# A change to a kernel

A Trainium2 kernel in raw Bass. Each change is traced through the code before it is run; then its result is given, and at the end why.

## The inputs

From the reference program:

~~~python
D_MODEL = 1024
BATCH = 1
SEQ = 256
DEPTH = 2
N_A_LAYERS = DEPTH // 2
N_B_LAYERS = DEPTH - N_A_LAYERS
N_DENSE_LAYERS = (DEPTH + 1) // 2
N_MOE_LAYERS = DEPTH // 2
N_META = 16
RG_BLOCK_WIDTH = 128
D_RNN = (4 * D_MODEL // 3) // RG_BLOCK_WIDTH * RG_BLOCK_WIDTH
N_RG_BLOCKS = D_RNN // RG_BLOCK_WIDTH
CONV_WIDTH = 4
RG_C = 8.0
N_HEADS = D_MODEL // 64
QK_NOPE = 64
QK_ROPE = 32
V_HEAD = 64
KV_LORA = D_MODEL // 4
Q_LORA = 3 * D_MODEL // 8
ROPE_THETA = 10000.0
Q_BLOCK = 128
D_FF = 3 * D_MODEL
N_EXPERTS = 8
TOP_K = 2
E_FF = 7 * D_MODEL // 2
RMS_EPS = 1e-6
kernel_name = "yoco_rglru_mla_moe_hybrid"
~~~

The reference program's inputs, by name, type and shape:

~~~text
x: float32 [1, 256, 1024]
meta_tokens: float32 [16, 1024]
a_pre_norm: float32 [1, 1024]
a_w_in: float32 [1, 1024, 2560]
a_conv_w: float32 [1, 4, 1280]
a_conv_b: float32 [1, 1280]
a_gate_a_w: float32 [1, 10, 128, 128]
a_gate_a_b: float32 [1, 1280]
a_gate_x_w: float32 [1, 10, 128, 128]
a_gate_x_b: float32 [1, 1280]
a_lambda: float32 [1, 1280]
a_w_out: float32 [1, 1280, 1024]
a_post_norm: float32 [1, 1024]
kv_norm: float32 [1024]
kv_w_dkv: float32 [1024, 288]
kv_latent_norm: float32 [256]
kv_w_ukv: float32 [256, 2048]
b_pre_norm: float32 [1, 1024]
b_w_dq: float32 [1, 1024, 384]
b_q_norm: float32 [1, 384]
b_w_uq: float32 [1, 384, 1536]
b_w_o: float32 [1, 1024, 1024]
b_post_norm: float32 [1, 1024]
f_pre_norm: float32 [1, 1024]
f_w_gate_up: float32 [1, 1024, 6144]
f_w_down: float32 [1, 3072, 1024]
f_post_norm: float32 [1, 1024]
m_pre_norm: float32 [1, 1024]
m_router_w: float32 [1, 1024, 8]
m_router_b: float32 [1, 8]
m_w_gate_up: float32 [1, 8, 1024, 7168]
m_w_down: float32 [1, 8, 3584, 1024]
m_post_norm: float32 [1, 1024]
~~~

## The kernel

This version passes the check below. Parts that the changes do not touch are left out, as marked.

~~~python
from contextlib import ExitStack
import numpy as np
import concourse.bass as bass
from concourse import mybir
ALU = mybir.AluOpType
ACT = mybir.ActivationFunctionType
F32 = mybir.dt.float32
F32R = mybir.dt.float32r
I32 = mybir.dt.int32
AX_X = mybir.AxisListType.X
P = 128
D = 1024
KD = D // P
META, SEQ = 16, 256
T = META + SEQ
TB = [(0, 128), (128, 128), (256, 16)]
# ... lines 17 to 21 left out
QK = NOPE + ROPE
# ... lines 23 to 26 left out
NE, TOPK = 8, 2
EF = 3584
NT = 512
# ... lines 30 to 33 left out
RAW, SPLIT = 6, 3
# ... lines 35 to 72 left out
    for half in range(2):
# ... lines 74 to 79 left out
    for half in range(2):
# ... lines 81 to 132 left out
def yoco_kernel(nc, w, params, consts, gain_rows, x_tok, out):
    with ExitStack() as ctx:
        def sb(name, shape, dt=F32, stack=None):
            return (stack or ctx).enter_context(nc.sbuf_tensor(name, shape, dt))
        def sem(name):
            return ctx.enter_context(nc.semaphore(name))
# ... lines 139 to 143 left out
        small = sb("small", [P, 256])
        banks = [ctx.enter_context(nc.psum_tensor(f"bank{i}", [P, 512], F32)) for i in range(8)]
        def pr(name, c=None):
            a, b = PARAM[name]
            return par[:, a:b] if c is None else par[:, a + c:a + c + 1]
# ... lines 149 to 151 left out
        ident, ones, eps = cn("ident"), cn("ones"), pr("eps")
# ... lines 153 to 160 left out
        with ExitStack() as ph:
            x_in = sb("x_in", [P, 3, D], stack=ph)
# ... lines 163 to 175 left out
        with ExitStack() as ph:
# ... lines 177 to 186 left out
            v_tok = sb("v_tok", [P, 3, D], stack=ph)
            qT = sb("qT", [QK, 4, T], stack=ph)
            rope_a = sb("rope_a", [P, T], stack=ph)
            pT = sb("pT", [P, 2, 432], stack=ph)
        s_sb = mix.rearrange("p k n -> p (k n)")[:, 0:3 * 656].rearrange("p (h n) -> p h n", h=3)
        body.close()
        k_temp, rope_b = qT[:, 0, :], cq[:, 0, :]
# ... lines 194 to 201 stand in the diff
        eh_lo = sb("eh_lo", [P, KE, P], F32R)
        e_silu = sb("e_silu", [P, NT])
        e_h = sb("e_h", [P, 2, NT])
        y_exp = sb("y_exp", [P, D])
        sel = sb("sel", [P, 3, P], F32R)
        selT = sb("selT", [P, 3, P])
        grow = sb("grow", [P, D])
        rbias = sb("rbias", [P, NE])
        gw = sb("gw", [P, KD, NE])
# ... lines 211 to 217 stand in the diff
        pe_done = sem("pe_done")
        emptied = {"A": sem("emptied_by_act"), "V": sem("emptied_by_dve")}
        dve_step = sem("dve_step")
        sq_ready, root_taken, norm_f32, act_hi, act_lo, res_scaled, res_done = (
            sem("sq_ready"), sem("root_taken"), sem("norm_f32"), sem("act_hi"), sem("act_lo"), sem("res_scaled"),
            sem("res_done"))
        conv_done, xc_hi_done, xc_lo_done = sem("conv_done"), sem("xc_hi_done"), sem("xc_lo_done")
        lam_abs, lam_exp = sem("lam_abs"), sem("lam_exp")
        loga_ready, a_ready, root_in, root_done, scan_done = (
            sem("loga_ready"), sem("a_ready"), sem("root_in"), sem("root_done"), sem("scan_done"))
        gated, gelu_done = sem("gated"), sem("gelu_done")
        z_f32, z_hi, z_lo = sem("z_f32"), sem("z_hi"), sem("z_lo")
        fhi_done, flo_done = sem("fhi_done"), sem("flo_done")
# ... lines 231 to 238 stand in the diff
            sem("sel_done"), sem("x_hi_done"), sem("x_lo_done"), sem("selT_done"), sem("gate_done"))
# ... lines 240 to 246 stand in the diff
            sem("fin_sum"), sem("fin_std"), sem("fin_done"), sem("out_written"))
        c8 = small[:, 0:RB]
        lt = [small[:, 16 * k + 16:16 * k + 16 + RB] for k in range(6)]
        smax, nbias, rsum, rcp = (small[:, 112 + 16 * k:112 + 16 * k + 9] for k in range(4))
        mss, mrs = small[:, 192:195], small[:, 208:211]
        def rows(a):
# ... lines 253 to 257 left out
        def source(name, j):
            return {
# ... lines 260 to 269 left out
                "ukv": lambda: w_ukv[:, :, D * j:D * j + D],
# ... lines 271 to 278 left out
        step = {}
        block = ctx.enter_context(nc.Block())
        @block.tensor
        def _(pe):
            count = [0]
            def mark(ins, *keys):
                ins.then_inc(pe_done, 1)
                count[0] += 1
                for key in keys:
                    step[key] = count[0]
            def bank_of(name, j):
# ... lines 290 to 292 left out
                return banks[n % BANKS]
# ... lines 294 to 426 left out
            for g in range(4):
                wc = chunk("uq", g)
                for i, (name, m) in enumerate((("qn", 2 * g), ("qn", 2 * g + 1), ("qro", g), ("qsw", g))):
                    columns_tile(name, m, wc, P * i, (cq_hi, cq_lo), KQ, P, *([("chunk", CH[("uq", g)])] if i == 3 else []))
                for h in range(4 * g, 4 * g + 4):
# ... lines 432 to 435 left out
                    for b, (t0, n) in enumerate(TB):
                        ps = bank_of("s", (h, b))
                        mark(nc.tensor.matmul(ps[0:n, 0:SC[b][1]], qT[:, h % 4, t0:t0 + n], kT[:, h, 0:SC[b][1]],
# ... lines 439 to 457 left out
            for half in range(2):
                pe.wait_ge(res_done, RES["bo"] + 4 * half + 4)
                for b, (t0, n) in enumerate(TB):
                    for c in range(4):
                        last = nc.tensor.transpose(banks[2 * b + half][0:n, P * c:P * c + P],
                                                   hT[:, 4 * half + c, t0:t0 + n], ident)
                    mark(last, ("h_tok", b, half))
            pe.wait_ge(gw_done, 1)
            for b, (t0, n) in enumerate(TB):
                for k in range(KD):
                    last = nc.tensor.matmul(banks[6][0:n, NE * b:NE * b + NE], hT[:, k, t0:t0 + n], gw[:, k, :],
                                            start=(k == 0), stop=(k == KD - 1))
            mark(last, "logits")
            pe.wait_ge(assigned, 1)
            a = rt[:, 0, :]
            for b in range(3):
                for bb in range(b + 1):
                    last = nc.tensor.matmul(banks[7][:, NE * b:NE * b + NE], cn("tri") if bb == b else ones,
                                            a[:, NE * bb:NE * bb + NE], start=(bb == 0), stop=(bb == b))
            for bb in range(3):
                last = nc.tensor.matmul(banks[7][:, 3 * NE:4 * NE], ones, a[:, NE * bb:NE * bb + NE],
# ... lines 479 to 495 stand in the diff
            def expert(it):
                def emark(ins, *keys):
                    mark(ins, *(("e",) + key for key in keys))
                def echunk(c):
                    pe.wait_ge(lo_done, it * EC + (NC0 + c + 1))
                    s = (NC0 + c) % SPLIT
                    k = 4 if c < 4 * UT else 2
                    return [x[s][:].rearrange("p (k n) -> p k n", k=k) for x in (w_hi, w_lo)]
                pe.wait_ge(x_hi_done, it + 1)
                pe.wait_ge(x_lo_done, it + 1)
                def turn(j):
# ... lines 507 to 522 stand in the diff
                            c = 4 * j + 2 * g + kh
                            wc = echunk(c)
                            for k in range(4):
                                kk = 4 * kh + k
# ... lines 527 to 536 stand in the diff
                                                    start=(b == 0), stop=(b == 2))
                        emark(last, ("gate",))
                    if d == 3:
                        turn(UT - 1)
                    if d == 5:
                        pe.wait_ge(eh_lo_done, (it + 1) * UT)
                        for b in range(3):
                            last = nc.tensor.transpose(banks[6][:, P * b:P * b + P], sel[:, b, :].bitcast(F32), ident)
                        emark(last, ("selT",))
# ... lines 546 to 552 stand in the diff
                            ff = 2 * d + f
# ... lines 554 to 573 stand in the diff
            at(eng, "tile", TN[(name, j)])
# ... lines 575 to 580 stand in the diff
        def slot_free_in_loop(eng, it, c):
            if c >= SPLIT:
                at_expert(eng, it, "chunk", c - SPLIT)
            else:
                eng.wait_ge(pe_done, it * step["per_expert"] + (step[("e", "chunk", EC + c - SPLIT)] - step["per_expert"]))
        @block.sync
        def _(sp):
            sp.dma_start(con[:], consts).then_inc(in_const, 16)
            for b, (t0, n) in enumerate(TB):
                sp.dma_start(x_in[0:n, b, :], x_tok[t0:t0 + n, :]).then_inc(in_x, 16)
            sp.dma_start(par[:], params).then_inc(in_par, 16)
            for n, (name, j, cols) in enumerate(PLAN):
                if n >= RAW:
                    sp.wait_ge(lo_done, n - RAW + 1)
                src = source(name, j)
                sp.dma_start(raw[n % RAW][:, 0:cols].rearrange("p (k n) -> p k n", k=src.shape[1]), src)\
                    .then_inc(landed[n % RAW], 16)
            def expert_loads(it, e, chunks=EC):
                up = w["m_w_gate_up"][0, bass.ds(e, 1)].rearrange("a (k p) n -> p (a k) n", p=P)
                dn = w["m_w_down"][0, bass.ds(e, 1)].rearrange("a (k p) n -> p (a k) n", p=P)
                for c in range(chunks):
                    slot = (NC0 + c) % RAW
                    sp.wait_ge(lo_done, it * EC + (NC0 + c - RAW + 1))
                    if c < 4 * UT:
                        j, g, kh = c // 4, c // 2 % 2, c % 2
                        src = up[:, 4 * kh:4 * kh + 4, EF * g + NT * j:EF * g + NT * j + NT]
                    else:
                        f = 2 * (c - 4 * UT)
                        src = dn[:, f:f + 2, :]
                    sp.dma_start(raw[slot][:].rearrange("p (k n) -> p k n", k=src.shape[1]), src)\
                        .then_inc(landed[slot], 16)
            with sp.Fori(0, NE) as e:
                expert_loads(e, e)
            sp.wait_ge(rounds_ready, 1)
            rounds = sp.value_load(rounds_i[0:1, 0:1], min_val=1, max_val=3)
            with sp.If(rounds > 1):
                with sp.Fori(1, rounds) as r:
# ... lines 618 to 626 stand in the diff
        def _(pool):
            pool.wait_ge(krope_done, 1)
            at(pool, "tile", TN[("cq", KQ - 1)])
# ... lines 630 to 652 stand in the diff
            def ahead(n):
                while issued[0] <= min(n, NC0 - 1):
                    c = issued[0]
                    name, j, cols = PLAN[c]
                    act.wait_ge(landed[c % RAW], 16 * (c // RAW + 1))
                    slot_free(act, c)
                    src, dst = raw[c % RAW][:, 0:cols], w_hi[c % SPLIT]
                    dst = dst[:, 0:cols] if name not in ("dkr", "uq") else dst[:, :]
                    for d, s in pieces(name, source(name, j).shape[1], src, dst):
                        last = nc.scalar.copy(d, s)
                    last.then_inc(hi_done, 1)
                    issued[0] += 1
            def empty(name, j, dst, func=ACT.Copy, rows=None, **kw):
# ... lines 666 to 668 left out
            def empty_squared(name, m, dst, square):
                ps = at_tile(act, name, m)
                nc.scalar.activation(dst, ps[:, 0:T], ACT.Copy)
                nc.scalar.activation(square, ps[:, 0:T], ACT.Square).then_inc(emptied["A"], 1)
            def squares(after, n):
                for k in range(KD):
                    act.wait_ge(after, n + k + 1)
                    nc.scalar.activation(sq[:, k, :], hT[:, k, :], ACT.Square).then_inc(sq_ready, 1)
            def root(name):
                i, kn = NORM[name], NORMS[NORM[name]][1]
                at(act, "sum", name)
                nc.scalar.activation(rstd[:, i % 2, :], banks[6 + i % 2][:, 0:T], ACT.Sqrt, bias=eps,
                                     scale=1.0 / (kn * P)).then_inc(root_taken, 1)
            def rounded(name, dst, src, kn):
                for k in range(kn):
                    act.wait_ge(norm_f32, NORMED[name] + k + 1)
                    nc.scalar.copy(dst[:, k, 0:T], src[:, k, :]).then_inc(act_hi, 1)
# ... lines 686 to 692 left out
            nc.scalar.activation(lt[2], lt[1], ACT.Exp, scale=-1.0).then_inc(lam_exp, 1)
            for j in range(RB // 2):
# ... lines 695 to 697 left out
                for m in range(2 * j - 2, 2 * j) if j else ():
                    act.wait_ge(conv_done, m + 1)
                    nc.scalar.copy(xc_hi[:, m, :], xc[:, m, :]).then_inc(xc_hi_done, 1)
            for m in (RB - 2, RB - 1):
                act.wait_ge(conv_done, m + 1)
                nc.scalar.copy(xc_hi[:, m, :], xc[:, m, :]).then_inc(xc_hi_done, 1)
# ... lines 704 to 711 left out
            for half in range(2):
# ... lines 713 to 720 left out
                nc.scalar.activation(th, th, ACT.Sqrt, scale=-1.0).then_inc(root_done, 1)
# ... lines 722 to 740 left out
            def f_round(m):
                act.wait_ge(emptied["V"], EMPTIED[TN[("f_u", m)]])
                nc.scalar.copy(hid_hi[:, m, :], f_h[:, m % 4, :]).then_inc(fhi_done, 1)
# ... lines 744 to 777 left out
            for half in range(2):
                ahead(CH[("ukv", half)] + 2)
                for m in range(4 * half, 4 * half + 4):
                    ps = at_tile(act, "kn", m)
                    nc.scalar.copy(kT[0:NOPE, 2 * m, :], ps[0:NOPE, 0:T])
                    nc.scalar.copy(kT[0:NOPE, 2 * m + 1, :], ps[NOPE:P, 0:T]).then_inc(emptied["A"], 1)
                for b, (t0, n) in enumerate(TB):
                    empty("v", (b, half), v_tok[0:n, b, 512 * half:512 * half + 512], rows=slice(0, n))
            for h in range(HEADS + LAG + 2):
                if h < HEADS:
                    if h % 4 == 0:
                        g = h // 4
                        ahead(CH[("uq", g)] + 2)
                        for m in (2 * g, 2 * g + 1):
                            ps = at_tile(act, "qn", m)
                            i = 2 * (m % 2)
                            nc.scalar.copy(qT[0:NOPE, i, :], ps[0:NOPE, 0:T])
                            nc.scalar.copy(qT[0:NOPE, i + 1, :], ps[NOPE:P, 0:T]).then_inc(emptied["A"], 1)
                    act.wait_ge(max_done, h + 1)
                    for b, (t0, n) in enumerate(TB):
                        c, kn = SC[b]
                        i = 3 * (h % 3) + b
                        last = nc.scalar.activation(s_sb[0:n, h % 3, c:c + kn], s_sb[0:n, h % 3, c:c + kn], ACT.Exp,
                                                    bias=nbias[0:n, i:i + 1], scale=QK ** -0.5,
                                                    accum_out=rsum[0:n, i:i + 1])
                    last.then_inc(exp_done, 1)
                if LAG <= h < HEADS + LAG:
                    t = h - LAG
                    ps = at_tile(act, "pt", t)
                    if t >= 2:
                        at(act, "tile", TN[("o", t - 2)])
                    nc.scalar.copy(pT[:, t % 2, 0:416], ps[:, 0:416])
                    nc.scalar.copy(pT[0:META, t % 2, 416:432], ps[0:META, 416:432]).then_inc(emptied["A"], 1)
# ... lines 811 to 814 left out
                if h >= LAG + 3 and h % 2:
                    k = (h - LAG - 3) // 2
                    act.wait_ge(emptied["A"], EMPTIED[TN[("o", 2 * k + 1)]])
                    nc.scalar.copy(u_hi[:, k, :], sq[:, k, :]).then_inc(act_hi, 1)
# ... lines 819 to 821 left out
                    empty_squared("b_out", m, mix[:, m, :], sq[:, m, :])
            def split(it, c, free):
                slot = (NC0 + c) % RAW
                act.wait_ge(landed[slot], it * (16 * EC // RAW) + 16 * ((NC0 + c) // RAW + 1))
                free()
                nc.scalar.copy(w_hi[(NC0 + c) % SPLIT][:], raw[slot][:]).then_inc(hi_done, 1)
# ... lines 828 to 859 stand in the diff
            def expert(it):
                for c in range(EC):
                    split(it, c + 2, lambda: slot_free_in_loop(act, it, c + 2))
                    if c % 4 == 0 and 1 <= c // 4 <= UT:
                        j = c // 4 - 1
# ... lines 865 to 871 stand in the diff
                        nc.scalar.copy(eh_hi[:, 4 * j:4 * j + 4, :],
                                       banks[6][:, :].rearrange("p (f n) -> p f n", f=4)).then_inc(eh_hi_done, 1)
                    if c == 4 * UT + 6:
                        at_expert(act, it, "selT")
# ... lines 876 to 882 stand in the diff
                for n in range(2):
                    nc.scalar.activation(y_exp[:, NT * n:NT * n + NT], banks[4 + n][:, :], ACT.Copy,
                                         scale=cur[:, 6:7]).then_inc(y_done, 1)
# ... lines 886 to 895 stand in the diff
            act.wait_ge(fin_std, 1)
            nc.scalar.activation(mrs, mss, ACT.Sqrt, bias=eps, scale=1.0 / D).then_inc(fin_std, 1)
        @block.vector
        def _(dve):
            issued = [0]
            steps = [0]
            def link(ins):
                ins.then_inc(dve_step, 1)
                steps[0] += 1
                dve.wait_ge(dve_step, steps[0])
            def ahead(n):
                while issued[0] <= min(n, NC0 - 1):
# ... lines 908 to 912 left out
                    src, hi, lo = raw[c % RAW][:, 0:cols], w_hi[c % SPLIT][:], w_lo[c % SPLIT][:]
                    if not full:
                        hi, lo = hi[:, 0:cols], lo[:, 0:cols]
                    for (d, s), (h, _) in zip(pieces(name, k, src, lo), pieces(name, k, src, hi.bitcast(F32))):
                        last = nc.vector.tensor_tensor(d, s, h, ALU.subtract)
# ... lines 918 to 924 left out
            def scaled(dst, src, gain, k, r):
                return nc.vector.scalar_tensor_tensor(out=dst[:, k, :], in0=src[:, k, :], scalar=pr(gain, k),
                                                      in1=r, op0=ALU.mult, op1=ALU.mult)
            def normalise(parts, r):
                blocks = [(p, k) for p in parts for k in range(p[6])]
                for i in range(len(blocks) + 2):
                    if i < len(blocks):
                        (name, lo, hi, dst, src, gain, _), k = blocks[i]
                        scaled(dst, src, gain, k, r).then_inc(norm_f32, 1)
                    if i >= 2:
                        (name, lo, hi, dst, src, gain, _), k = blocks[i - 2]
                        dve.wait_ge(act_hi, PART[name] + k + 1)
                        nc.vector.tensor_tensor(lo[:, k, 0:T], dst[:, k, :], hi[:, k, 0:T].bitcast(F32),
                                                ALU.subtract).then_inc(act_lo, 1)
# ... lines 939 to 957 left out
            nc.vector.tensor_tensor(lt[1], pr("lam"), lt[0], ALU.max).then_inc(lam_abs, 1)
# ... lines 959 to 976 left out
            def conv(m):
# ... lines 978 to 980 left out
                for k in range(1, CONV):
                    ins = nc.vector.scalar_tensor_tensor(out=xc[:, m, :], in0=xr_gy[:, m, k:k + T],
# ... lines 983 to 1002 left out
            for half in range(2):
                hs = slice(half * HB, half * HB + HB)
                dve.wait_ge(emptied["A"], EMPTIED[TN[("i", half * HB + HB - 1)]])
                nc.vector.tensor_tensor(r_la[:, hs, :], r_la[:, hs, :], c8[:, hs, None].to_broadcast([P, HB, T]),
                                        ALU.mult).then_inc(loga_ready, 1)
                nc.vector.tensor_tensor(ig[:, hs, :], ig[:, hs, :], xc[:, hs, :], ALU.mult).then_inc(gated, 1)
            for half in range(2):
# ... lines 1010 to 1014 left out
                nc.vector.scalar_tensor_tensor(out=th, in0=xc[:, hs, :], scalar=1.0, in1=th, op0=ALU.add,
                                               op1=ALU.mult).then_inc(root_in, 1)
# ... lines 1017 to 1026 left out
            for half in range(2):
                hs = slice(half * HB, half * HB + HB)
                dve.wait_ge(gelu_done, half + 1)
                nc.vector.tensor_tensor(xc[:, hs, :], xc[:, hs, :], xr_gy[:, hs, 0:T], ALU.mult).then_inc(z_f32, 1)
# ... lines 1031 to 1070 left out
            ins = nc.vector.tensor_tensor(k_temp[NOPE:QK, :], ps[0:ROPE, 0:T], cn("sin")[0:ROPE, :], ALU.mult)
# ... lines 1072 to 1082 left out
            nc.vector.memset(banks[6][:, 0:3 * NE], 0.0).then_inc(gw_done, 1)
            nc.vector.memset(cur[:], 0.0)
            dve.wait_ge(krope_copied, 1)
            for h in range(HEADS + LAG + 3):
                if h < HEADS:
                    if h % 4 == 0:
# ... lines 1089 to 1094 left out
                        nc.vector.tensor_tensor(rope_b[:, :], ps[:, 0:T], cn("sin"), ALU.mult)\
                            .then_inc(emptied["V"], 1)
                        dve.wait_ge(emptied["V"], EMPTIED[TN[("qsw", g)]])
                        link(nc.vector.tensor_tensor(rope_a[:, :], rope_a[:, :], rope_b[:, :], ALU.add))
# ... lines 1099 to 1101 left out
                    if h >= 3:
                        at(dve, "tile", TN[("pt", h - 3)])
                    i = 3 * (h % 3)
                    for b, (t0, n) in enumerate(TB):
                        c, kn = SC[b]
                        ps = at_tile(dve, "s", (h, b))
                        nc.vector.tensor_tensor_reduce(s_sb[0:n, h % 3, c:c + kn], ps[0:n, 0:kn],
                                                       cn(f"mask{b}")[0:n, :], 1.0, -3.0e38, ALU.add, ALU.max,
                                                       smax[0:n, i + b:i + b + 1]).then_inc(emptied["V"], 1)
                    dve.wait_ge(emptied["V"], EMPTIED[TN[("s", (h, 2))]])
                    nc.vector.tensor_scalar(nbias[:, i:i + 3], smax[:, i:i + 3], -(QK ** -0.5), None, ALU.mult)\
                        .then_inc(max_done, 1)
                if 1 <= h < HEADS + 1:
# ... lines 1115 to 1118 left out
                    for b, (t0, n) in enumerate(TB):
                        c, kn = SC[b]
                        last = nc.vector.tensor_scalar(s_sb[0:n, t % 3, c:c + kn], s_sb[0:n, t % 3, c:c + kn],
                                                       rcp[0:n, i + b:i + b + 1], None, ALU.mult)
                    last.then_inc(prob_done, 1)
                if h >= LAG + 4 and h % 2 == 0:
                    k = (h - LAG - 4) // 2
                    dve.wait_ge(act_hi, PART["o"] + k + 1)
                    nc.vector.tensor_tensor(u_lo[:, k, :], sq[:, k, :], u_hi[:, k, :].bitcast(F32), ALU.subtract)\
# ... lines 1128 to 1131 left out
            def split(it, c):
                dve.wait_ge(hi_done, it * EC + (NC0 + c + 1))
                s = (NC0 + c) % SPLIT
                nc.vector.tensor_tensor(w_lo[s][:], raw[(NC0 + c) % RAW][:], w_hi[s][:].bitcast(F32), ALU.subtract)\
                    .then_inc(lo_done, 1)
            for c in range(2):
                split(0, c)
            a_, g_, lg, p_, o1, o2, pos, t_ = (rt[:, k, :] for k in range(8))
            cols = rt[:, 9, :]
            m1, i1, m2, i2, s_, t3, c_ = (cols[:, 3 * k:3 * k + 3] for k in range(7))
            def v3(x):
# ... lines 1143 to 1148 stand in the diff
            at(dve, "logits")
            link(nc.vector.tensor_tensor(v3(lg), v3(banks[6][:, 0:3 * NE]), wide(mrs), ALU.mult))
            dve.wait_ge(in_rows, 48)
            link(nc.vector.tensor_tensor(v3(lg), v3(lg), rbias[:, None, :].to_broadcast([P, 3, NE]), ALU.add))
            link(nc.vector.tensor_reduce(m1, v3(lg), AX_X, ALU.max))
            nc.vector.tensor_tensor(v3(lg), v3(lg), wide(m1), ALU.subtract).then_inc(logit_in, 1)
            dve.wait_ge(logit_exp, 1)
            link(nc.vector.tensor_reduce(s_, v3(lg), AX_X, ALU.add))
            link(nc.vector.reciprocal(s_, s_))
            link(nc.vector.tensor_tensor(v3(p_), v3(lg), wide(s_), ALU.mult))
            for m_, i_, o_ in ((m1, i1, o1), (m2, i2, o2)):
                link(nc.vector.tensor_reduce(m_, v3(p_), AX_X, ALU.max))
                link(nc.vector.tensor_tensor(v3(t_), v3(p_), wide(m_), ALU.is_equal))
                link(nc.vector.scalar_tensor_tensor(out=t_, in0=t_, scalar=-float(NE), in1=cn("expert"),
                                                    op0=ALU.mult, op1=ALU.add))
                link(nc.vector.tensor_reduce(i_, v3(t_), AX_X, ALU.min))
                link(nc.vector.tensor_scalar(i_, i_, float(NE), None, ALU.add))
                link(nc.vector.tensor_tensor(v3(o_), v3(cn("expert")), wide(i_), ALU.is_equal))
                link(nc.vector.scalar_tensor_tensor(out=p_, in0=o_, scalar=-2.0, in1=p_, op0=ALU.mult, op1=ALU.add))
            link(nc.vector.tensor_tensor(t_, o1, o2, ALU.add))
            nc.vector.tensor_tensor(v3(a_), v3(t_), wide(cn("valid")), ALU.mult).then_inc(assigned, 1)
            link(nc.vector.tensor_tensor(s_, m1, m2, ALU.add))
            link(nc.vector.reciprocal(s_, s_))
            nc.vector.tensor_tensor(m1, m1, s_, ALU.mult)
            link(nc.vector.tensor_tensor(m2, m2, s_, ALU.mult))
            nc.vector.tensor_tensor(v3(o1), v3(o1), wide(m1), ALU.mult)
            link(nc.vector.tensor_tensor(v3(o2), v3(o2), wide(m2), ALU.mult))
            link(nc.vector.tensor_tensor(g_, o1, o2, ALU.add))
            at(dve, "positions")
            link(nc.vector.scalar_tensor_tensor(out=pos, in0=banks[7][:, 0:3 * NE], scalar=1.0, in1=a_,
                                                op0=ALU.add, op1=ALU.mult))
            link(nc.vector.tensor_scalar(pos, pos, -1.0, None, ALU.add))
            def choose(e, linked):
                for b in range(3):
                    nc.vector.tensor_scalar(cur[:, b:b + 1], v3(pos)[:, b, bass.ds(e, 1)], 0.0, None, ALU.add)
                for b in range(3):
                    ins = nc.vector.tensor_scalar(cur[:, 3 + b:4 + b], v3(g_)[:, b, bass.ds(e, 1)], 0.0, None, ALU.add)
                linked(ins)
                for b in range(3):
                    ins = nc.vector.tensor_scalar(sel[:, b, :], cn("iota"), cur[:, b:b + 1], None, ALU.is_equal)
                ins.then_inc(sel_done, 1)
                for b in range(3):
                    ins = nc.vector.tensor_scalar(v3(pos)[:, b, bass.ds(e, 1)], cur[:, b:b + 1], -float(P), None,
                                                  ALU.add)
                linked(ins)
            choose(0, link)
            link(nc.vector.tensor_reduce(c_[:, 0:1], banks[7][:, 3 * NE:4 * NE], AX_X, ALU.max))
            nc.vector.tensor_scalar(c_[:, 1:2], c_[:, 0:1], float(P), 1.0, ALU.is_gt, ALU.add)
# ... lines 1197 to 1208 stand in the diff
            LINKS = 2
            def expert(it, e):
                done = [0]
                def elink(ins):
                    ins.then_inc(loop_step, 1)
                    done[0] += 1
# ... lines 1215 to 1226 stand in the diff
                        dve.wait_ge(eh_hi_done, it * UT + (j + 1))
                        nc.vector.tensor_tensor(eh_lo[:, 4 * j:4 * j + 4, :],
                                                banks[6][:, :].rearrange("p (f n) -> p f n", f=4),
                                                eh_hi[:, 4 * j:4 * j + 4, :].bitcast(F32), ALU.subtract)\
                            .then_inc(eh_lo_done, 1)
                    if c == 4 * UT + 2:
                        at_expert(dve, it, "gate")
                        nc.vector.tensor_copy(cur[:, 6:7], banks[7][:, 0:1]).then_inc(gate_done, 1)
                    if c == 4 * UT + 6:
# ... lines 1236 to 1256 stand in the diff
            for b, (t0, n) in enumerate(TB):
                link(nc.vector.scalar_tensor_tensor(out=y_acc[0:n, b, :], in0=y_acc[0:n, b, :],
                                                    scalar=mrs[0:n, b:b + 1], in1=grow[0:n, :],
                                                    op0=ALU.mult, op1=ALU.mult))
                nc.vector.tensor_tensor(y_acc[0:n, b, :], y_acc[0:n, b, :], h_tok[0:n, b, :], ALU.add)\
                    .then_inc(fin_done, 1)
_WEIGHTS = ["a_w_in", "a_gate_a_w", "a_gate_x_w", "a_w_out", "kv_w_dkv", "kv_w_ukv", "b_w_dq", "b_w_uq", "b_w_o",
            "f_w_gate_up", "f_w_down", "m_w_gate_up", "m_w_down"]
_VECTORS = {"a_pre": "a_pre_norm", "conv_b": "a_conv_b", "ga_b": "a_gate_a_b", "gx_b": "a_gate_x_b",
            "lam": "a_lambda", "a_post": "a_post_norm", "kv_norm": "kv_norm", "latent": "kv_latent_norm",
            "b_pre": "b_pre_norm", "q_norm": "b_q_norm", "b_post": "b_post_norm", "f_pre": "f_pre_norm",
            "f_post": "f_post_norm", "m_pre": "m_pre_norm"}
def shape_constants():
# ... lines 1270 to 1276 left out
    put("valid", [[float(i < n) for _, n in TB] for i in range(P)])
    put("expert", np.tile(np.arange(NE) + NE, 3)[None, :])
    for b, (t0, n) in enumerate(TB):
        width = CONST[f"mask{b}"][1] - CONST[f"mask{b}"][0]
        put(f"mask{b}", np.where(np.arange(width)[None, :] <= t0 + np.arange(P)[:, None], 0.0, -1.0e30))
    half = ROPE // 2
# ... lines 1283 to 1289 left out
def kernel(**inputs):
# ... lines 1291 to 1299 left out
    put("router_w", x["m_router_w"][0].reshape(KD, P, NE).transpose(1, 0, 2).reshape(P, KD * NE))
    put("eps", EPS)
# ... lines 1302 to 1304 left out
    arrays["gain_rows"] = np.concatenate([x["m_pre_norm"].reshape(1, -1), x["m_post_norm"].reshape(1, -1),
# ... lines 1306 to 1313 left out
~~~

## The check

Each version is built for the chip and then run in the instruction-level simulator with its race detector on. The run must end, and the outputs must be finite and agree with the reference within bounds. A version can fail by a data race, a semaphore race, a deadlock, NaN or inf, wrong values, a read of memory that it has not written, or a refusal by the build. The simulator fills memory that was never written with NaN and refuses most reads of bytes that still belong to an earlier tile.

## Change 1, to the kernel above

~~~diff
--- before.py
+++ after.py
@@ -194,8 +194,8 @@
         SC = [(0, 128), (128, 256), (384, T)]
         eh_hi = sb("eh_hi", [P, KE, P], F32R)
         h_tok = sb("h_tok", [P, 3, D])
-        u_thi = sb("u_thi", [P, 3, D], F32R)
-        u_tlo = sb("u_tlo", [P, 3, D], F32R)
+        h_thi = sb("h_thi", [P, 3, D], F32R)
+        h_tlo = sb("h_tlo", [P, 3, D], F32R)
         y_acc = sb("y_acc", [P, 3, D])
         x_hi = sb("x_hi", [P, KD, P], F32R)
         x_lo = sb("x_lo", [P, KD, P], F32R)
@@ -211,7 +211,6 @@
         rt = sb("rt", [P, 10, 3 * NE])
         cur = sb("cur", [P, 8])
         rounds_i = sb("rounds_i", [1, 1], I32)
-        m_gain = e_h[:].rearrange("p a n -> p (a n)")
         landed = [sem(f"landed{i}") for i in range(RAW)]
         hi_done, lo_done = sem("hi_done"), sem("lo_done")
         in_const, in_par, in_x, in_rows = sem("in_const"), sem("in_par"), sem("in_x"), sem("in_rows")
@@ -231,8 +230,8 @@
         krope_done, krope_copied, qrope_done = sem("krope_done"), sem("krope_copied"), sem("qrope_done")
         max_done, exp_done, prob_done = sem("max_done"), sem("exp_done"), sem("prob_done")
         gw_done, hsum_done, rstd_t = sem("gw_done"), sem("hsum_done"), sem("h_std_done")
-        u_tok_done, logit_in, logit_exp, assigned = (
-            sem("u_tok_done"), sem("logit_in"), sem("logit_exp"), sem("assigned"))
+        h_lo_done, logit_in, logit_exp, assigned = (
+            sem("h_lo_done"), sem("logit_in"), sem("logit_exp"), sem("assigned"))
         rounds_ready = sem("rounds_ready")
         h_tok_done = sem("h_tok_done")
         sel_done, x_hi_done, x_lo_done, selT_done, gate_done = (
@@ -240,7 +239,7 @@
         silu_done, eh_done, eh_hi_done, eh_lo_done = (
             sem("silu_done"), sem("eh_done"), sem("eh_hi_done"), sem("eh_lo_done"))
         y_done, added = sem("y_done"), sem("added")
-        h_scaled, u_f32_done, u_hi_done = sem("h_scaled"), sem("u_f32_done"), sem("u_hi_done")
+        h_hi_done = sem("h_hi_done")
         pads_zeroed, mrs_done = sem("pads_zeroed"), sem("mrs_done")
         loop_step = sem("loop_step")
         fin_sum, fin_std, fin_done, out_written = (
@@ -479,17 +478,22 @@
                                         start=(bb == 0), stop=(bb == 2))
             mark(last, "positions")
             pe.wait_ge(h_tok_done, 6)
-            def gather(done):
-                for part, src in enumerate((u_thi, u_tlo)):
-                    for k in range(KD):
+            def gather():
+                for b in range(3):
+                    nc.tensor.matmul(banks[7][:, 1:2], sel[:, b, :].bitcast(F32), mrs[:, b:b + 1],
+                                     start=(b == 0), stop=(b == 2))
+                for k in range(KD):
+                    for part, src in enumerate((h_thi, h_tlo)):
                         for b in range(3):
-                            last = nc.tensor.matmul(banks[2 * part + k // 4][:, P * (k % 4):P * (k % 4) + P],
+                            last = nc.tensor.matmul(banks[k // 4][:, P * (k % 4):P * (k % 4) + P],
                                                     src[:, b, P * k:P * k + P], sel[:, b, :],
-                                                    start=(b == 0), stop=(b == 2))
-                    done(last, part)
-            pe.wait_ge(u_tok_done, 3)
+                                                    start=(part == 0 and b == 0), stop=(part == 1 and b == 2))
+                return last
+            def scatter(bank, b, n):
+                return nc.tensor.matmul(bank[:, :], selT[:, b, :], y_exp[:, NT * n:NT * n + NT], start=True, stop=True)
+            pe.wait_ge(h_lo_done, 3)
             pe.wait_ge(sel_done, 1)
-            gather(lambda last, part: mark(last, ("first_x", part)))
+            mark(gather(), "first_x")
             pe.wait_ge(rounds_ready, 1)
             rounds = pe.value_load(rounds_i[0:1, 0:1], min_val=1, max_val=3)
             base = step["loop"] = count[0]
@@ -507,16 +511,12 @@
                     pe.wait_ge(eh_done, it * UT + (j + 1))
                     if j:
                         pe.wait_ge(eh_lo_done, it * UT + j)
-                    else:
-                        pe.wait_ge(added, it * 6 + 1)
                     for f in range(4):
                         last = nc.tensor.transpose(banks[6][:, P * f:P * f + P], e_h[:, j % 2, P * f:P * f + P], ident)
                     emark(last, ("turned", j))
                 for j in range(UT):
                     if j >= 2:
                         pe.wait_ge(eh_done, it * UT + (j - 1))
-                    if j == 1:
-                        pe.wait_ge(added, it * 6 + 1)
                     for g in range(2):
                         ps = banks[2 * (j % 2) + g]
                         for kh in range(2):
@@ -527,10 +527,18 @@
                                 last = product(ps[:, :], (x_hi[:, kk, :], x_lo[:, kk, :]), [x[:, k, :] for x in wc],
                                                kk == 0, kk == KD - 1)
                             emark(last, ("chunk", c), *([("up", j)] if g and kh else []))
+                            if c < 6:
+                                pe.wait_ge(selT_done, it + 1)
+                                pe.wait_ge(y_done, it * 2 + (2 if c >= 2 else 1))
+                                if c >= 3:
+                                    pe.wait_ge(added, it * 6 + (c - 1))
+                                emark(scatter(banks[(7, 4, 5)[c % 3]], c % 3, c // 3), ("scattered", c))
                     if j:
                         turn(j - 1)
                 for d in range(KE // 2):
                     wc = echunk(4 * UT + d)
+                    if d == 0:
+                        pe.wait_ge(added, it * 6 + 7)
                     if d == 1:
                         for b in range(3):
                             last = nc.tensor.matmul(banks[7][:, 0:1], sel[:, b, :].bitcast(F32), cur[:, 3 + b:4 + b],
@@ -546,7 +554,7 @@
                     if d == 9:
                         pe.wait_ge(sel_done, it + 2)
                         pe.wait_ge(eh_done, (it + 1) * UT)
-                        gather(lambda last, part: emark(last, ("x", part)))
+                        emark(gather(), ("x",))
                     pe.wait_ge(eh_lo_done, it * UT + ((2 * d + 1) // 4 + 1))
                     for n in range(2):
                         for f in range(2):
@@ -554,20 +562,16 @@
                             last = product(banks[4 + n][:, :], (eh_hi[:, ff, :], eh_lo[:, ff, :]),
                                            [x[:, f, NT * n:NT * n + NT] for x in wc], ff == 0, ff == KE - 1)
                     emark(last, ("chunk", 4 * UT + d))
-                pe.wait_ge(selT_done, it + 1)
-                for n in range(2):
-                    pe.wait_ge(y_done, it * 2 + (n + 1))
-                    if n == 0:
-                        pe.wait_ge(x_lo_done, it + 2)
-                    for b in range(3):
-                        i = 3 * n + b
-                        last = nc.tensor.matmul(banks[(6, 7, 2, 3, 4, 5)[i]][:, :], selT[:, b, :],
-                                                y_exp[:, NT * n:NT * n + NT], start=True, stop=True)
-                        emark(last, ("scattered", i))
             with pe.Fori(0, rounds) as r:
                 with pe.Fori(0, NE) as e:
                     expert(r * NE + e)
             step["per_expert"] = count[0] - base
+            last_it = rounds * NE
+            pe.wait_ge(selT_done, last_it + 1)
+            pe.wait_ge(y_done, last_it * 2 + 2)
+            pe.wait_ge(x_lo_done, last_it + 1)
+            for i in range(6):
+                mark(scatter(banks[(7, 6, 5, 4, 3, 2)[i]], i // 2, i % 2), ("last_scattered", i))
         def at(eng, *key):
             eng.wait_ge(pe_done, step[key if len(key) > 1 else key[0]])
         def at_tile(eng, name, j):
@@ -575,6 +579,8 @@
             return banks[TN[(name, j)] % BANKS]
         def at_expert(eng, it, *key):
             eng.wait_ge(pe_done, it * step["per_expert"] + step[("e",) + key])
+        def at_last(eng, rounds, i):
+            eng.wait_ge(pe_done, rounds * (NE * step["per_expert"]) + (step[("last_scattered", i)] - step["per_expert"]))
         def slot_free(eng, n):
             if n >= SPLIT:
                 at(eng, "chunk", n - SPLIT)
@@ -618,9 +624,11 @@
                     with sp.Fori(0, NE) as e:
                         expert_loads(r * NE + e, e)
             expert_loads(rounds * NE, 0, 2)
+            sp.wait_ge(fin_done, 1)
+            sp.dma_start(out[0:P - META, :], y_acc[META:P, 0, :]).then_inc(out_written, 16)
+            sp.wait_ge(fin_done, 2)
+            sp.dma_start(out[P - META:2 * P - META, :], y_acc[:, 1, :]).then_inc(out_written, 16)
             sp.wait_ge(fin_done, 3)
-            sp.dma_start(out[0:P - META, :], y_acc[META:P, 0, :]).then_inc(out_written, 16)
-            sp.dma_start(out[P - META:2 * P - META, :], y_acc[:, 1, :]).then_inc(out_written, 16)
             sp.dma_start(out[2 * P - META:SEQ, :], y_acc[0:META, 2, :]).then_inc(out_written, 16)
             sp.wait_ge(out_written, 48)
         @block.gpsimd
@@ -630,23 +638,19 @@
             nc.gpsimd.tensor_copy(kT[NOPE:QK, :, :], rope_a[NOPE:QK, None, :].to_broadcast([ROPE, HEADS, T]))\
                 .then_inc(krope_copied, 1)
             pool.wait_ge(res_done, RES["bo"] + 1)
-            pool.dma_start(m_gain, gain_rows[0:1, 0:D].to_broadcast([P, D])).then_inc(in_rows, 16)
             pool.dma_start(grow[:], gain_rows[0:1, D:2 * D].to_broadcast([P, D])).then_inc(in_rows, 16)
             pool.dma_start(rbias[:], gain_rows[0:1, 2 * D:2 * D + NE].to_broadcast([P, NE])).then_inc(in_rows, 16)
+            nc.gpsimd.memset(selT[:], 0.0).then_inc(selT_done, 1)
+            nc.gpsimd.memset(y_exp[:], 0.0).then_inc(y_done, 2)
             pool.wait_ge(res_done, RES["bo"] + KD)
-            nc.gpsimd.memset(u_thi[:, 2, :].bitcast(F32), 0.0)
-            nc.gpsimd.memset(u_tlo[:, 2, :].bitcast(F32), 0.0).then_inc(pads_zeroed, 1)
-            pool.wait_ge(in_rows, 48)
+            nc.gpsimd.memset(h_thi[:, 2, :].bitcast(F32), 0.0)
+            nc.gpsimd.memset(h_tlo[:, 2, :].bitcast(F32), 0.0).then_inc(pads_zeroed, 1)
+            nc.gpsimd.memset(y_acc[:], 0.0).then_inc(added, 1)
             for b, (t0, n) in enumerate(TB):
-                pool.wait_ge(h_scaled, b + 1)
-                nc.gpsimd.tensor_tensor(y_acc[0:n, b, :], y_acc[0:n, b, :], m_gain[0:n, :], ALU.mult)\
-                    .then_inc(u_f32_done, 1)
-            for b, (t0, n) in enumerate(TB):
-                pool.wait_ge(u_hi_done, b + 1)
-                nc.gpsimd.tensor_tensor(u_tlo[0:n, b, :], y_acc[0:n, b, :], u_thi[0:n, b, :].bitcast(F32),
-                                        ALU.subtract).then_inc(u_tok_done, 1)
-            pool.wait_ge(u_tok_done, 3)
-            nc.gpsimd.memset(y_acc[:], 0.0).then_inc(added, 1)
+                pool.wait_ge(h_tok_done, 2 * b + 2)
+                pool.wait_ge(h_hi_done, b + 1)
+                nc.gpsimd.tensor_tensor(h_tlo[0:n, b, :], h_tok[0:n, b, :], h_thi[0:n, b, :].bitcast(F32),
+                                        ALU.subtract).then_inc(h_lo_done, 1)
         @block.scalar
         def _(act):
             issued = [0]
@@ -828,32 +832,28 @@
             root("bo")
             for c in range(2):
                 split(0, c, lambda: slot_free(act, NC0 + c))
-            for half in range(2):
-                for b, (t0, n) in enumerate(TB):
+            for b, (t0, n) in enumerate(TB):
+                for half in range(2):
+                    i = 2 * b + half
                     at(act, "h_tok", b, half)
-                    nc.scalar.copy(h_tok[0:n, b, 512 * half:512 * half + 512], banks[2 * b + half][0:n, :])\
-                        .then_inc(h_tok_done, 1)
-            act.wait_ge(h_tok_done, 6)
+                    nc.scalar.activation(e_h[0:n, half, :], banks[i][0:n, :], ACT.Square,
+                                         accum_out=small[0:n, 220 + i:221 + i]).then_inc(hsum_done, 1)
+                    act.wait_ge(hsum_done, i + 1)
+            act.wait_ge(hsum_done, 7)
+            nc.scalar.activation(mrs, mss, ACT.Sqrt, bias=eps, scale=1.0 / D).then_inc(rstd_t, 1)
+            act.wait_ge(pads_zeroed, 1)
             for b, (t0, n) in enumerate(TB):
-                nc.scalar.activation(y_acc[0:n, b, :], h_tok[0:n, b, :], ACT.Square,
-                                     accum_out=mss[0:n, b:b + 1]).then_inc(hsum_done, 1)
-            act.wait_ge(hsum_done, 3)
-            nc.scalar.activation(mrs, mss, ACT.Sqrt, bias=eps, scale=1.0 / D).then_inc(rstd_t, 1)
-            act.wait_ge(mrs_done, 1)
-            for b, (t0, n) in enumerate(TB):
-                nc.scalar.activation(y_acc[0:n, b, :], h_tok[0:n, b, :], ACT.Copy, scale=mrs[0:n, b:b + 1])\
-                    .then_inc(h_scaled, 1)
+                for half in range(2):
+                    last = nc.scalar.copy(h_thi[0:n, b, 512 * half:512 * half + 512], banks[2 * b + half][0:n, :])
+                last.then_inc(h_hi_done, 1)
             act.wait_ge(logit_in, 1)
             nc.scalar.activation(rt[:, 2, :], rt[:, 2, :], ACT.Exp).then_inc(logit_exp, 1)
-            act.wait_ge(pads_zeroed, 1)
-            for b, (t0, n) in enumerate(TB):
-                act.wait_ge(u_f32_done, b + 1)
-                nc.scalar.copy(u_thi[0:n, b, :], y_acc[0:n, b, :]).then_inc(u_hi_done, 1)
             def take_x():
-                xf = x_hi[:].rearrange("p k n -> p (k n)")
-                nc.scalar.copy(xf[:, 0:512], banks[0][:, :])
-                nc.scalar.copy(xf[:, 512:1024], banks[1][:, :]).then_inc(x_hi_done, 1)
-            at(act, "first_x", 0)
+                for k in range(KD):
+                    last = nc.scalar.activation(x_hi[:, k, :], banks[k // 4][:, P * (k % 4):P * (k % 4) + P], ACT.Copy,
+                                                scale=pr("m_pre", k))
+                last.then_inc(x_hi_done, 1)
+            at(act, "first_x")
             take_x()
             act.wait_ge(rounds_ready, 1)
             rounds = act.value_load(rounds_i[0:1, 0:1], min_val=1, max_val=3)
@@ -865,7 +865,8 @@
                         at_expert(act, it, "up", j)
                         if j:
                             act.wait_ge(eh_done, it * UT + j)
-                        nc.scalar.activation(e_silu[:], banks[2 * (j % 2)][:, :], ACT.Silu).then_inc(silu_done, 1)
+                        nc.scalar.activation(e_silu[:], banks[2 * (j % 2)][:, :], ACT.Silu,
+                                             scale=cur[:, 7:8]).then_inc(silu_done, 1)
                     if c % 4 == 0 and 2 <= c // 4 <= UT + 1:
                         j = c // 4 - 2
                         at_expert(act, it, "turned", j)
@@ -876,7 +877,7 @@
                         nc.scalar.copy(selT[:], banks[6][:, 0:3 * P].rearrange("p (b n) -> p b n", b=3))\
                             .then_inc(selT_done, 1)
                     if c == 4 * UT + 10:
-                        at_expert(act, it, "x", 0)
+                        at_expert(act, it, "x")
                         take_x()
                 at_expert(act, it, "chunk", EC - 1)
                 act.wait_ge(gate_done, it + 1)
@@ -886,10 +887,10 @@
             with act.Fori(0, rounds) as r:
                 with act.Fori(0, NE) as e:
                     expert(r * NE + e)
-            act.wait_ge(added, rounds * (NE * 6) + 1)
             for b, (t0, n) in enumerate(TB):
                 for half in range(2):
                     i = 2 * b + half
+                    act.wait_ge(added, rounds * (NE * 6) + (i + 2))
                     nc.scalar.activation(e_h[0:n, half, :], y_acc[0:n, b, 512 * half:512 * half + 512],
                                          ACT.Square, accum_out=small[0:n, 220 + i:221 + i]).then_inc(fin_sum, 1)
                     act.wait_ge(fin_sum, i + 1)
@@ -1143,6 +1144,14 @@
                 return x.rearrange("p (b e) -> p b e", b=3)
             def wide(x):
                 return x[:, :, None].to_broadcast([P, 3, NE])
+            for b, (t0, n) in enumerate(TB):
+                for half in range(2):
+                    at(dve, "h_tok", b, half)
+                    nc.vector.tensor_copy(h_tok[0:n, b, 512 * half:512 * half + 512], banks[2 * b + half][0:n, :])\
+                        .then_inc(h_tok_done, 1)
+            halves = small[:, 220:226].rearrange("p (b h) -> p b h", h=2)
+            dve.wait_ge(hsum_done, 6)
+            nc.vector.tensor_reduce(mss, halves, AX_X, ALU.add).then_inc(hsum_done, 1)
             dve.wait_ge(rstd_t, 1)
             nc.vector.reciprocal(mrs, mrs).then_inc(mrs_done, 1)
             dve.wait_ge(mrs_done, 1)
@@ -1197,12 +1206,16 @@
             link(nc.vector.tensor_scalar(c_[:, 2:3], c_[:, 0:1], 2.0 * P, None, ALU.is_gt))
             link(nc.vector.tensor_tensor(c_[:, 1:2], c_[:, 1:2], c_[:, 2:3], ALU.add))
             nc.vector.tensor_copy(rounds_i[0:1, 0:1], c_[0:1, 1:2]).then_inc(rounds_ready, 1)
-            def take_x():
-                xf = x_lo[:].rearrange("p k n -> p (k n)")
-                nc.vector.tensor_copy(xf[:, 0:512], banks[2][:, :])
-                nc.vector.tensor_copy(xf[:, 512:1024], banks[3][:, :]).then_inc(x_lo_done, 1)
-            at(dve, "first_x", 1)
-            take_x()
+            def take_x(n):
+                dve.wait_ge(x_hi_done, n)
+                nc.vector.tensor_copy(cur[:, 7:8], banks[7][:, 1:2])
+                for k in range(KD):
+                    last = nc.vector.scalar_tensor_tensor(
+                        out=x_lo[:, k, :], in0=banks[k // 4][:, P * (k % 4):P * (k % 4) + P], scalar=pr("m_pre", k),
+                        in1=x_hi[:, k, :].bitcast(F32), op0=ALU.mult, op1=ALU.subtract)
+                last.then_inc(x_lo_done, 1)
+            at(dve, "first_x")
+            take_x(1)
             dve.wait_ge(added, 1)
             dve.wait_ge(rounds_ready, 1)
             rounds = dve.value_load(rounds_i[0:1, 0:1], min_val=1, max_val=3)
@@ -1215,12 +1228,18 @@
                     dve.wait_ge(loop_step, it * LINKS + done[0])
                 for c in range(EC):
                     split(it, c + 2)
+                    if 2 <= c < 8:
+                        i = c - 2
+                        at_expert(dve, it, "scattered", i)
+                        y = y_acc[:, i % 3, NT * (i // 3):NT * (i // 3) + NT]
+                        nc.vector.tensor_tensor(y, y, banks[(7, 4, 5)[i % 3]][:, :], ALU.add).then_inc(added, 1)
                     if c % 4 == 0 and 1 <= c // 4 <= UT:
                         j = c // 4 - 1
                         dve.wait_ge(silu_done, it * UT + (j + 1))
                         if j >= 2:
                             at_expert(dve, it, "turned", j - 2)
-                        nc.vector.tensor_tensor(e_h[:, j % 2, :], banks[2 * (j % 2) + 1][:, :], e_silu[:], ALU.mult)\
+                        nc.vector.scalar_tensor_tensor(out=e_h[:, j % 2, :], in0=banks[2 * (j % 2) + 1][:, :],
+                                                       scalar=cur[:, 7:8], in1=e_silu[:], op0=ALU.mult, op1=ALU.mult)\
                             .then_inc(eh_done, 1)
                     if c % 4 == 0 and 2 <= c // 4 <= UT + 1:
                         j = c // 4 - 2
@@ -1236,21 +1255,17 @@
                         at_expert(dve, it, "selT")
                         choose((e + 1) % NE, elink)
                     if c == 4 * UT + 10:
-                        at_expert(dve, it, "x", 1)
-                        take_x()
-                for n in range(2):
-                    for b in range(3):
-                        i = 3 * n + b
-                        at_expert(dve, it, "scattered", i)
-                        y = y_acc[:, b, NT * n:NT * n + NT]
-                        nc.vector.tensor_tensor(y, y, banks[(6, 7, 2, 3, 4, 5)[i]][:, :], ALU.add)\
-                            .then_inc(added, 1)
+                        at_expert(dve, it, "x")
+                        take_x(it + 2)
                 assert done[0] == LINKS
             with dve.Fori(0, rounds) as r:
                 with dve.Fori(0, NE) as e:
                     expert(r * NE + e, e)
+            for i in range(6):
+                at_last(dve, rounds, i)
+                y = y_acc[:, i // 2, NT * (i % 2):NT * (i % 2) + NT]
+                nc.vector.tensor_tensor(y, y, banks[(7, 6, 5, 4, 3, 2)[i]][:, :], ALU.add).then_inc(added, 1)
             dve.wait_ge(fin_sum, 6)
-            halves = small[:, 220:226].rearrange("p (b h) -> p b h", h=2)
             nc.vector.tensor_reduce(mss, halves, AX_X, ALU.add).then_inc(fin_std, 1)
             dve.wait_ge(fin_std, 2)
             link(nc.vector.reciprocal(mrs, mrs))
~~~

### Trace

1. Hunks in order.
- Buffers: `u_thi`/`u_tlo` become `h_thi`/`h_tlo`, same shapes. The `m_gain` view of `e_h` goes.
- Semaphores: `u_tok_done` becomes `h_lo_done`. `h_scaled`, `u_f32_done` and `u_hi_done` give way to `h_hi_done`.
- PE: `gather` adds a matmul into `banks[7][:, 1:2]` and sums hi and lo into banks 0 and 1. `scatter` is new. In the loop, scatters move to chunks 0 to 5 on banks 7, 4, 5. Six last scatters follow the loop. Two `added` waits go and others arrive.
- `at_last` is a new helper.
- Sync: output DMAs are staggered over `fin_done` 1, 2, 3.
- Pool: the `m_gain` DMA, its wait and its multiply go. Memsets of `selT` and `y_exp` come, and `h_tlo` is computed from `h_tok`.
- ACT: squares come from PSUM into `e_h` with sums in `small[:, 220..225]`. `h_thi` copies, a `take_x` with gain, and a Silu scale `cur[:, 7:8]` follow. Final squares wait per half.
- DVE: `h_tok` copies, the `mss` reduction, a new `take_x(n)`, in-loop adds at c = 2..7, a rescaled `e_h`, and six last adds.

2. Renames. `h_thi` and `h_tlo` are written by ACT and Pool, with pads of block 2 zeroed first. ACT waits `pads_zeroed` before its copies. Pool waits `h_hi_done >= b+1`, and PE waits `h_lo_done >= 3`. No printed use of an old name remains.

3. First statistics. DVE copies six halves in b-major order, so `h_tok_done` 2b+2 covers block b for Pool. ACT gives `hsum_done` 1..6, DVE waits 6 and adds one, and ACT waits 7. `mss` is reduced on all partitions, including rows 16 and up of block 2. The passing tail makes the same full-height read of `halves` after writes only to `[0:n]`; what initialises those bytes is in left-out lines. Unselected rows have sel = 0, so only a non-finite value would matter.

4. Do ACT and DVE meet in one bank here? ACT's Square and DVE's `tensor_copy` both read `banks[2b+half]` after the same `("h_tok", b, half)` mark, and nothing orders the two reads. The Trainium skill's PSUM page says two engines on one bank and quadrant collide, reads against reads included. The bytes are only read, so whether the race detector reports it is open. This stays a possible B.

5. First gather and bank 7. PE waits `h_lo_done 3` and `sel_done 1`, then writes `banks[7][:, 1:2]`. DVE raises `sel_done` inside `choose(0, link)` and only afterwards runs `tensor_reduce(c_[:, 0:1], banks[7][:, 3 * NE:4 * NE], ...)`. The columns are 1 and 24..31, in the same bank, with no wait between. That is a second bank conflict if execution arrives there.

6. Pool's removed DMA and its semaphore. Before, three DMAs incremented `in_rows`: `m_gain`, `grow` and `rbias`, which is 3 × 16 = 48. Pool waited `in_rows >= 48` before multiplying by `m_gain`. After, only `grow` and `rbias` remain, 32 in all. Pool's own wait is removed with them. Is there another waiter? In the vector block, between two hunks and unchanged, stands:
`dve.wait_ge(in_rows, 48)`
directly before `rbias` is added to the logits.

7. Could another increment supply the missing 16? The sync block is visible: `con` goes to `in_const`, `x_in` to `in_x`, `par` to `in_par`, weights to `landed`, outputs to `out_written`. None touches `in_rows`. The router weights come inside `params` (`put("router_w", ...)`), and `gw_done` is raised by DVE. Left-out ACT or DVE lines cannot be inspected. However, a fourth DMA on this semaphore in the old code would have made 64, and Pool's 48 would not have proved that `m_gain` had landed. The old count closes exactly at three DMAs. So the value stops at 32 and DVE never passes 48.

8. What follows from the stop. DVE issues neither `logit_in` nor `assigned`. ACT sits at `act.wait_ge(logit_in, 1)`. PE has issued the logits and sits at `pe.wait_ge(assigned, 1)`. Sync loads as far as slots allow and then waits on `lo_done`, which DVE no longer raises. Pool can finish. Nothing in that ring raises `in_rows`.

9. Do the waits before that point complete? PE's h_tok transposes need `res_done`, unchanged. DVE's copies need their marks. `rstd_t` comes after `hsum_done` 7, then `mrs_done` is DVE's own. `at(dve, "logits")` needs PE's matmuls, which need only `gw_done`. All of that proceeds, so DVE reaches the 48.

10. Loop counts, briefly. Pool seeds `selT_done` 1, `y_done` 2, `added` 1. At it = 0, c = 0 waits 1 and 1, met. At c = 3, `added >= 2` is met by add i = 0, which DVE does at c = 2 after splitting chunk 4. At c = 5, `added >= 4` is add i = 2. d = 0 waits 7, all six. For a middle it = 5: c = 0 needs `y_done >= 11`, which is 2 + 2·4 + 1, the first half of it = 4. On the last trip of one round, it = 7, d = 0 needs 49 = 1 + 48. After the loop `last_it` = 8 needs `selT_done` 9, `y_done` 18, `x_lo_done` 9, each reached. These counts balance.

11. `cur[:, 7:8]` is written in `take_x` ahead of the `x_lo_done` increment. PE waits for that before the up chunks, and ACT waits for `("up", j)`. Its next write, at c = 4·UT+10, follows the last `silu_done`. The scatter onto bank 7 also follows that copy. The arithmetic, rstd on both gate and up with the gain folded into x, is sound.

12. Early memsets of `selT` and `y_exp`. They lie between `e_h` and `grow` in allocation order, and both of those were written after the same `res_done` wait in the old code. No new suspicion stands on printed lines.

13. Weighing. The wait for 48 against 32 available is met on every schedule, before the expert loop and before the bank 7 conflict of step 5. The read-read overlap of step 4 comes earlier but is schedule-dependent, and no bytes are written. The forecast is that the kernel stalls with DVE at `in_rows`, ACT at `logit_in` and PE at `assigned`.

Verdict before the run: it deadlocks (chance of passing: 3 in 100).

### Result

The version failed with a data race.

~~~text
PsumBankConflict: PSUM bank conflict (core 0): DVE READ(bank0) and the earlier Activation READ(bank0) both use PSUM bank 0, partitions 0-31, and nothing orders them: the earlier instruction is Activation instruction #504 and engine DVE is only synchronized with Activation instructions through #503.
Prior Instruction I-6689 : ACT Activation wait:S[pe_done]>=253 out=[dt.float32@e_h_set:[[1024, 128], [1, 512]], dt.float32@small_set+220:[[256, 128], [1, 1]]] in=[dt.float32@bank0_set:[[512, 128], [1, 512]], 0, 1, 0] func=ActivationFunctionType.Square  update:S[hsum_done]++1
Current Instruction I-8160 : DVE TensorCopy wait:S[pe_done]>=253 out=[dt.float32@h_tok_set:[[3072, 128], [1, 512]]] in=[dt.float32@bank0_set:[[512, 128], [1, 512]]]  update:S[h_tok_done]++1
~~~

## Trying a fix

Step 4 holds: ACT's `Square` #504 and DVE's `TensorCopy` both read bank 0 after `pe_done` 253, unordered. Steps 5 and 6 name two hidden faults, cured here too: the bank 7 reduction after `sel_done`, and `in_rows` 48 against 32.

~~~diff
--- before.py
+++ after.py
@@ -1148,4 +1148,5 @@
                 for half in range(2):
                     at(dve, "h_tok", b, half)
+                    dve.wait_ge(hsum_done, 2 * b + half + 1)
                     nc.vector.tensor_copy(h_tok[0:n, b, 512 * half:512 * half + 512], banks[2 * b + half][0:n, :])\
                         .then_inc(h_tok_done, 1)
@@ -1158,5 +1159,5 @@
             at(dve, "logits")
             link(nc.vector.tensor_tensor(v3(lg), v3(banks[6][:, 0:3 * NE]), wide(mrs), ALU.mult))
-            dve.wait_ge(in_rows, 48)
+            dve.wait_ge(in_rows, 32)
             link(nc.vector.tensor_tensor(v3(lg), v3(lg), rbias[:, None, :].to_broadcast([P, 3, NE]), ALU.add))
             link(nc.vector.tensor_reduce(m1, v3(lg), AX_X, ALU.max))
@@ -1201,6 +1202,6 @@
                                                   ALU.add)
                 linked(ins)
+            link(nc.vector.tensor_reduce(c_[:, 0:1], banks[7][:, 3 * NE:4 * NE], AX_X, ALU.max))
             choose(0, link)
-            link(nc.vector.tensor_reduce(c_[:, 0:1], banks[7][:, 3 * NE:4 * NE], AX_X, ALU.max))
             nc.vector.tensor_scalar(c_[:, 1:2], c_[:, 0:1], float(P), 1.0, ALU.is_gt, ALU.add)
             link(nc.vector.tensor_scalar(c_[:, 2:3], c_[:, 0:1], 2.0 * P, None, ALU.is_gt))
~~~

ACT raises `hsum_done` once per bank in the order in which DVE copies, and its later `h_thi` copies wait for 7, raised after those copies. No cycle arises. The 32 matches two DMAs, and every early bank 7 read now precedes `sel_done`. The loop counts balance on recount. What remains is the early Pool memsets of `selT` and `y_exp` over memory whose former use stands partly in left-out lines, and the unprinted initialisation of `small`. Chance of passing: 80 in 100.

The patched version passed the check.

The run passed, so the three edits together satisfy the check; none was tested alone, and the patched version was not run on a chip. The `hsum_done` wait cures the reported fault. It gives up the overlap of ACT's square and DVE's copy on one bank and keeps the rest of the change. The forecast's doubts about the `selT` and `y_exp` memsets and `small` rested on left-out lines; the check reported nothing there.

## Why change 1 failed

The deciding rule is in the Trainium skill's PSUM page: two engines on one bank and quadrant collide, reads against reads included. A shared wait on PE's transposes orders each reader after PE, not against the other reader. Before the change ACT alone read these banks here and then squared `h_tok` from SBUF.

The check stopped at this first conflict, so no run showed the other two faults by themselves. The same bank rule decides step 5: DVE's count reduction and PE's gather need an order, and the fix puts the reduction before the `sel_done` that frees PE's gather. Step 6 rests on plain counting: a wait passes only if the increments that remain reach its count.

By that page a chip is harmed when the accesses overlap: status 1004 and mostly wrong data for the readers. Both engines leave the same PE count with no order between them, so overlap is possible (not run).

The trace in hindsight. Step 4 named the exact pair and rule, then left open whether the detector reports it. Step 13 ranked it below the stall as "schedule-dependent, and no bytes are written". Both reasons fail. The detector judges missing order, which is missing on every schedule, and the page cited in step 4 counts read against read. The printed lines show no `hsum_done` wait before DVE's first copy, and the pair comes before `dve.wait_ge(in_rows, 48)`. Step 9's "All of that proceeds" skipped the conflict of step 4.

The arithmetic of steps 6 to 8 stands: two DMAs give 32. No run reached that stall, and the patched version has `dve.wait_ge(in_rows, 32)`.

To carry over. When a change gives a second engine its own access to a PSUM bank, look for an order between the two engines wherever they share a quadrant, reads against reads included. A shared wait on the PE does not order them. Rank a missing order that comes earlier in the program above a later stall.
